# A change to a kernel

A Trainium2 kernel in raw Bass. Each change is traced through the code before it is run; then its result is given, and at the end why.

## The inputs

From the reference program:

~~~python
D_MODEL = 1024
BATCH = 1
SEQ = 1024
DEPTH = 1
DEC_BATCH = 8
DEC_SEQ = 1
PAST_LEN = 8192
PAGE_SIZE = 128
HGRN_HEADS = 4
HGRN_DK = 128
HGRN_DV = 128
HGRN_KEY_WIDTH = HGRN_HEADS * HGRN_DK
HGRN_VAL_WIDTH = HGRN_HEADS * HGRN_DV
CHUNK = 32
CONV_WIDTH = 512
CONV_K = 3
IN_WIDTH = 2 * HGRN_KEY_WIDTH + 2 * HGRN_VAL_WIDTH + 3 * CONV_WIDTH + 2 * D_MODEL
N_EXPERTS = 64
TOP_K = 8
N_GROUPS = 8
TOPK_GROUPS = 4
EXPERT_FF = 256
SHARED_FF = 256
ROUTED_SCALE = 2.5
MOE_BLOCK = 128
NORM_EPS = 1e-6
kernel_name = "hgrn2_shortconv_moe_adaln_decode_step"
_drawn_inputs = setup_inputs
def setup_inputs(seed: int = 0) -> dict:
    key = jax.random.key(seed)
    ks = jax.random.split(key, 32)
    nrm = lambda k, shape, scale: jax.random.normal(k, shape, jnp.float32) * scale
    D = D_MODEL
    return {
        "x_prompt": nrm(ks[0], (BATCH, SEQ, D), 1.0),
        "x_sample": nrm(ks[1], (DEC_BATCH, DEC_SEQ, D), 1.0),
        "state_hgrn": nrm(ks[2], (DEPTH, DEC_BATCH, HGRN_HEADS, HGRN_DK, HGRN_DV), 0.3),
        "state_conv": nrm(ks[3], (DEPTH, DEC_BATCH, CONV_K - 1, CONV_WIDTH), 1.0),
        "c_prompt": nrm(ks[4], (BATCH, D), 1.0),
        "c_sample": nrm(ks[5], (DEC_BATCH, D), 1.0),
        "w_ada": nrm(ks[6], (DEPTH, D, 6 * D), 0.5 * D ** -0.5),
        "b_ada": nrm(ks[7], (DEPTH, 6 * D), 0.02),
        "norm_mix_g": 1.0 + nrm(ks[8], (DEPTH, D), 0.02),
        "norm_ffn_g": 1.0 + nrm(ks[9], (DEPTH, D), 0.02),
        "w_in": nrm(ks[10], (DEPTH, D, IN_WIDTH), D ** -0.5),
        "lb_logits": nrm(ks[11], (DEPTH + 1, HGRN_KEY_WIDTH), 0.3),
        "hgrn_norm_g": 1.0 + nrm(ks[12], (DEPTH, HGRN_HEADS, HGRN_DV), 0.02),
        "conv_w": nrm(ks[13], (DEPTH, CONV_K, CONV_WIDTH), CONV_K ** -0.5),
        "conv_b": nrm(ks[14], (DEPTH, CONV_WIDTH), 0.02),
        "w_out_hgrn": nrm(ks[15], (DEPTH, HGRN_VAL_WIDTH, D), HGRN_VAL_WIDTH ** -0.5),
        "w_out_conv": nrm(ks[16], (DEPTH, CONV_WIDTH, D), CONV_WIDTH ** -0.5),
        "w_o": nrm(ks[17], (DEPTH, D, D), D ** -0.5),
        "w_router": nrm(ks[18], (DEPTH, D, N_EXPERTS), D ** -0.5),
        "router_bias": nrm(ks[19], (DEPTH, N_EXPERTS), 0.01),
        "w_exp_gate": nrm(ks[20], (DEPTH, N_EXPERTS, D, EXPERT_FF), D ** -0.5),
        "w_exp_up": nrm(ks[21], (DEPTH, N_EXPERTS, D, EXPERT_FF), D ** -0.5),
        "w_exp_down": nrm(ks[22], (DEPTH, N_EXPERTS, EXPERT_FF, D), EXPERT_FF ** -0.5),
        "w_sh_gate": nrm(ks[23], (DEPTH, D, SHARED_FF), D ** -0.5),
        "w_sh_up": nrm(ks[24], (DEPTH, D, SHARED_FF), D ** -0.5),
        "w_sh_down": nrm(ks[25], (DEPTH, SHARED_FF, D), SHARED_FF ** -0.5),
        "final_norm_g": 1.0 + nrm(ks[26], (D,), 0.02),
    }
def setup_inputs(seed=0):
    import zlib
    import numpy as np
    out = dict(_drawn_inputs(seed))
    spreads = {}
    factors = {'hgrn_norm_g': 6.661, 'conv_b': 5.257, 'final_norm_g': 2.766}
    for name, (base, spread) in spreads.items():
        noise = np.random.default_rng([zlib.crc32(name.encode()), seed]).standard_normal(out[name].shape)
        drawn = base * np.exp(spread * noise) if base else spread * noise
        out[name] = __import__('jax').numpy.asarray(drawn.astype(out[name].dtype))
    for name, factor in factors.items():
        out[name] = (out[name] * factor).astype(out[name].dtype)
    return out
~~~

## The kernel

This version passes the check below. Parts that the changes do not touch are left out, as marked.

~~~python
from contextlib import ExitStack
import numpy as np
import concourse.bass as bass
from concourse import mybir
ALU = mybir.AluOpType
# ... lines 6 to 11 stand in the diff
P = 128
D = 1024
KD = D // P
T = 1024
NS = 8
TT = T + NS
TILES = T // P + 1
PIECE = TT // 3
PIECES = TT // PIECE
H = 4
HK = 128
W = 512
CH = W // P
CHUNK = 32
CPG = P // CHUNK
GROUPS = T // P
E = 64
EG = 8
FF = 256
# ... lines 31 to 34 left out
ROWS = ROW0 + TT + P
# ... lines 36 to 42 left out
def rows_of(t):
    return P if t < TILES - 1 else NS
class Steps:
    def __init__(self, eng, sem):
        self.eng, self.sem, self.n, self.shift = eng, sem, 0, 0
# ... lines 48 to 52 left out
    def link(self, ins):
        self.run(ins)
        self.settle()
    def enter(self, i, per):
        self.at, self.per = self.n, per
        self.shift = i * per
    def leave(self, times):
        assert self.n - self.at == self.per, (self.n - self.at, self.per)
        self.shift = 0
        self.n = self.at + self.per * times
def layer(nc, a, o):
    with ExitStack() as top:
        stage = top.enter_context(ExitStack())
        held = []
        def sem(name):
            held.append(stage.enter_context(nc.semaphore(name)))
            return held[-1]
        def next_stage():
            with nc.Block() as block:
                @block.gpsimd
                def _(pool):
                    for s in held:
# ... lines 75 to 82 stand in the diff
        x2_d = nc.dram_tensor("x2_d", [TT, D], F32).ap()
        xe_d = nc.dram_tensor("xe_d", [ROWS, XW], F32).ap()
# ... lines 85 to 91 stand in the diff
            return x_p[t * P:(t + 1) * P, :] if t < TILES - 1 else x_s
# ... lines 93 to 108 stand in the diff
            ada_in = [sem(f"ada_in{i}") for i in range(3)]
            ident_ok, par_T, par_ok, c_ok, cT_ok, cT_cp = (
                sem(n) for n in ("ident_ok", "par_T", "par_ok", "c_ok", "cT_ok", "cT_cp"))
            mod_ps, mod_ok, modT_ps, modT_ok, mod_out = (
# ... lines 113 to 119 stand in the diff
            with nc.Block() as block:
                @block.sync
                def _(sp):
                    for at, src in ((O_G, a["norm_mix_g"].rearrange("l (k p) -> (l k) p", p=P)),
                                    (O_LB, a["lb_logits"].rearrange("l (k p) -> (l k) p", p=P)),
                                    (O_HG, a["hgrn_norm_g"].rearrange("l h p -> (l h) p")),
                                    (O_CW, a["conv_w"].rearrange("l j (k p) -> (l j k) p", p=P)),
                                    (O_CB, a["conv_b"].rearrange("l (k p) -> (l k) p", p=P))):
# ... lines 128 to 134 stand in the diff
                        sp.dma_start(wada[:, n % 3], ada_v[:, :, n * 512:(n + 1) * 512]).then_inc(ada_in[n % 3], 16)
                    sp.wait_ge(mod_ok, NADA)
                    sp.dma_start(mod_d, mod[:]).then_inc(mod_out, 16)
                    sp.wait_ge(mod_out, 16)
                @block.gpsimd
                def _(pool):
                    pool.memset(ident[:], 0.0).then_inc(pool1, 1)
                    pool.wait_ge(pool1, 1)
                    pool.affine_select(out=ident[:], in_=ident[:], compare_op=ALU.not_equal, fill=1.0, base=0,
                                       pattern=[[-1, P]], channel_multiplier=1).then_inc(ident_ok, 1)
                    pool.memset(eps[:], EPS).then_inc(ident_ok, 1)
                @block.scalar
                def _(act):
                    for t in range(TILES):
                        act.dma_start(xn[0:rows_of(t), t, :], x_rows(t)).then_inc(x_in, 16)
                    act.wait_ge(c_in, 32)
                    act.activation(c_rows[:], c_rows[:], ACT.Silu).then_inc(c_ok, 1)
                    act.wait_ge(x_in, 16 * TILES)
# ... lines 153 to 159 stand in the diff
                    act.activation(rstd[:, 0:TILES - 1], ssq[:, 0:TILES - 1], ACT.Sqrt, scale=1.0 / D,
                                   bias=eps[:, 0:1]).then_inc(sd_ok, 1)
                    act.activation(rstd[0:NS, TILES - 1:], ssq[0:NS, TILES - 1:], ACT.Sqrt, scale=1.0 / D,
                                   bias=eps[0:NS, 0:1]).then_inc(sd_ok, 1)
                    act.wait_ge(modT_ok, 1)
                    for k in range(KD):
# ... lines 166 to 171 stand in the diff
                    pe.wait_ge(par_in, 16 * 5)
                    pe.transpose(banks[0][:, 0:NPAR], par_rows[:], ident[0:NPAR, 0:NPAR]).then_inc(par_T, 1)
                    pe.wait_ge(c_ok, 1)
# ... lines 175 to 179 left out
                    def cond(n):
                        pe.wait_ge(ada_in[n % 3], 16 * (n // 3 + 1))
                        if n >= 2:
                            pe.wait_ge(mod_ok, n - 1)
                        for k in range(KD):
                            last = pe.matmul(banks[n % 2][0:NS + 1, :], cT[:, k, :], wada[:, n % 3, k, :],
                                             start=(k == 0), stop=(k == KD - 1))
                        last.then_inc(mod_ps, 1)
                    for n in range(4):
                        cond(n)
                    pe.wait_ge(mod_ok, 4)
                    for k in range(2 * KD):
                        last = pe.transpose(banks[2][:, k * (NS + 1):(k + 1) * (NS + 1)], mod[:, k * P:(k + 1) * P],
# ... lines 193 to 196 left out
                    for k in range(KD):
                        for half in range(2):
                            n = 2 * k + half
                            if n >= 4:
                                pe.wait_ge((hT_ok, hT_s_ok)[half], k - 1)
                            for j in range(4):
                                t = 4 * half + j
                                last = pe.transpose(banks[2 + n % 4][:, j * P:(j + 1) * P], xn[:, t, k * P:(k + 1) * P],
                                                    ident[:])
                            last.then_inc(xT_ps, 1)
                    for k in range(KD):
                        last = pe.transpose(banks[6][:, k * NS:(k + 1) * NS], xn[0:NS, TILES - 1, k * P:(k + 1) * P],
                                            ident[0:NS, 0:NS])
                    last.then_inc(xT_ps, 1)
                    for n in range(4, NADA):
                        cond(n)
                @block.vector
                def _(dve):
                    s = Steps(dve, dve1)
# ... lines 216 to 222 left out
                    for t in range(TILES):
                        r = rows_of(t)
                        dve.tensor_scalar(xn[0:r, t, :], xn[0:r, t, :], rstd[0:r, t:t + 1], None,
                                          ALU.mult).then_inc(xn_ok, 1)
# ... lines 227 to 233 stand in the diff
                    dve.wait_ge(modT_ps, 1)
                    s.run(dve.tensor_copy(modT[:, 0:KD].rearrange("p k c -> p (k c)"), banks[2][:, 0:KD * (NS + 1)]))
                    m = KD * (NS + 1)
                    s.link(dve.tensor_scalar(modT[:, KD:].rearrange("p k c -> p (k c)"), banks[2][:, m:2 * m], 1.0, None,
                                             ALU.add))
                    dve.tensor_tensor(modT[:, KD:], modT[:, KD:],
                                      par[:, O_G:O_G + KD].unsqueeze(2).to_broadcast([P, KD, NS + 1]),
                                      ALU.mult).then_inc(modT_ok, 1)
                    dve.wait_ge(modT_ok, 1)
                    for k in range(KD):
                        dve.wait_ge(xT_ps, 2 * k + 2)
                        dve.tensor_scalar(hT[:, k, 512:T], banks[2 + (2 * k + 1) % 4][:], modT[:, KD + k, NS:NS + 1],
                                          modT[:, k, NS:NS + 1], ALU.mult, ALU.add).then_inc(hT_s_ok, 1)
# ... lines 247 to 255 stand in the diff
            bT = sb("bT", [P, CH, TT], ctx=c2)
            with ExitStack() as c3:
                fT = sb("fT", [P, CH, TT], ctx=c3)
                cvT = sb("cvT", [P, CH, TT], ctx=c3)
# ... lines 260 to 266 stand in the diff
            mT = sb("mT", [P, KD, TT], ctx=c2)
            next_stage()
            merge(nc, a, sb, sem, banks, gates_d, qT, bT, mT)
            next_stage()
            output_and_norm(nc, a, sb, sem, banks, ident, eps, mod_d, x2_d, xe_d, x_rows, mT, hT)
        with ExitStack() as c5:
# ... lines 273 to 280 left out
            slot_in = [top.enter_context(nc.semaphore(f"slot_in{i}")) for i in range(RING)]
            routing(nc, a, sb, sem, banks, hT, xe_d, acc_d, posm, table, total, tok, idle, iota, wexp, slot_in)
            next_stage()
# ... lines 284 to 340 stand in the diff
            act.sem_inc(ps_read, NB)
            def take(dst, func, first):
                for c in range(CH):
                    for n in range(PIECES):
                        r = c * PIECES + n
                        act.wait_ge(ps_full, first + r + 1)
                        act.activation(dst[:, c, n * PIECE:(n + 1) * PIECE], banks[r % NB][:, 0:PIECE],
                                       func).then_inc(ps_read, 1)
            take(qT, ACT.Silu, 0)
            take(fT, ACT.Sigmoid, PER)
            for r in range(VPER):
# ... lines 352 to 377 stand in the diff
    with ExitStack() as ctx:
        onesm = sb("onesm", [P, P], ctx=ctx)
        wg = [sb(f"wg{j}", [P, KD, P], ctx=ctx) for j in range(2)]
        gst = sb("gst", [P, PIECES, PIECE], ctx=ctx)
        wg_in = [sem("wg_in0"), sem("wg_in1")]
        gate_ps, gate_read, gate_free = sem("gate_ps"), sem("gate_read"), sem("gate_free")
        gate_out = [sem(f"gate_out{n}") for n in range(PIECES)]
        def gate_product(pe, tile, j, n):
            if n == 0:
                pe.wait_ge(wg_in[j], 16 * (tile // 2) + 16)
            pe.wait_ge(gate_read, tile * PIECES + n + 1)
            for k in range(KD):
                last = pe.matmul(banks[7][:, 0:PIECE], wg[j][:, k, :], hT[:, k, n * PIECE:(n + 1) * PIECE],
                                 start=(k == 0), stop=(k == KD - 1))
            last.then_inc(gate_ps, 1)
        def load_gate(sp, tile, j):
            sp.dma_start(wg[j][:], w_in[:, :, bass.ds(tile * P + GA, P)]).then_inc(wg_in[j], 16)
        def take_gate(act, tile, n):
            act.wait_ge(gate_ps, tile * PIECES + n + 1)
            act.wait_ge(gate_free, tile * PIECES + n + 1)
            act.activation(gst[:, n, :], banks[7][:, 0:PIECE], ACT.Copy).then_inc(gate_read, 1)
        def store_gate(pool, tile):
            for n in range(PIECES):
                pool.wait_ge(gate_read, tile * PIECES + n + 2)
                pool.dma_start(gates_d[bass.ds(tile, 1), :, n * PIECE:(n + 1) * PIECE].rearrange("a p t -> p (a t)"),
                               gst[:, n, :]).then_inc(gate_out[n], 16)
            for n in range(PIECES):
                pool.wait_ge(gate_out[n], tile * 16 + 16)
                pool.sem_inc(gate_free, 1)
        chunks = ExitStack()
        tile = lambda name, shape, dt=F32: sb(name, shape, dt, chunks)
# ... lines 409 to 427 left out
        S = tile("S", [P, CPG + 1, W])
        names = ("mk_lb mk_ln mk_cum mk_exp mk_rest mk_exe mk_q mk_k mk_kT mk_kR mk_att mk_am mk_v mk_U mk_S "
                 "mk_o mk_oc mk_f mk_const").split()
# ... lines 431 to 434 left out
        passed = sem("mk_passed")
        att_b, kT_b, o_b = banks[4], banks[5], banks[6]
        PAIRS = GROUPS // 2
        def grp(x, g):
            return x[:, :, bass.ds(g * P, P)]
# ... lines 440 to 443 left out
        def groups(eng, prepare, finish, enter=None, leave=None):
            prepare(0, 0)
            with eng.Fori(0, PAIRS - 1) as i:
# ... lines 447 to 454 left out
        with nc.Block() as block:
            @block.gpsimd
            def _(pool):
# ... lines 458 to 473 left out
                pool.sem_inc(gate_read, 1)
                pool.sem_inc(gate_free, PIECES)
                with pool.Fori(0, GROUPS) as g:
                    store_gate(pool, g)
            @block.scalar
            def _(act):
# ... lines 480 to 483 left out
                def prepare(g, b, between=None):
                    act.activation(h3(lnf[:]), grp(fT, g), ACT.Ln).then_inc(ln_ok, 1)
# ... lines 486 to 492 left out
                def finish(g, b, ahead):
                    for j in range(CPG):
                        rows = slice(j * CHUNK, (j + 1) * CHUNK)
                        act.activation(vblk[rows, :, j, :], vv[rows, bass.ds(g, 1), :].rearrange(
                            "p a (h v) -> p (a h) v", h=H), ACT.Copy).then_inc(v_ok, 1)
                    act.wait_ge(kT_ps, g + 1)
                    act.activation(kendR[:], kT_b[:], ACT.Copy).then_inc(kR_ok, 1)
                    act.activation(vst[:], vv[:, bass.ds(g, 1), :].rearrange("p a n -> p (a n)"),
                                   ACT.Copy).then_inc(v_ok, 1)
# ... lines 502 to 505 left out
                    act.activation(grp(qT, g), h3(o_b[:]), ACT.Copy).then_inc(o_ok, 1)
                groups(act, prepare, finish)
            @block.vector
            def _(dve):
# ... lines 510 to 512 left out
                s.run(dve.tensor_tensor(lbt[:, 0, :], l0, lbt[:, 2, :], ALU.subtract))
                s.run(dve.tensor_tensor(lbt[:, 1, :], l1, lbt[:, 2, :], ALU.subtract))
                s.settle()
                dve.sem_inc(lb_ok, 1)
# ... lines 517 to 521 left out
                for h in range(H):
                    s.run(dve.tensor_scalar(fT[:, h, :], fT[:, h, :], omlb[:, h:h + 1], lb[:, h:h + 1], ALU.mult, ALU.add))
                s.settle()
                dve.sem_inc(f_ok, 1)
                dve.wait_ge(const_ok, 5)
                def prepare(g, b):
                    dve.wait_ge(ln_ok, g + 1)
                    dve.tensor_tensor_scan(cum[:], reset[:], lnf[:], 0.0, ALU.mult, ALU.add).then_inc(cum_ok, 1)
                    s.run(dve.tensor_scalar(h3(kk[:]), grp(fT, g), -1.0, 1.0, ALU.mult, ALU.add))
                    dve.wait_ge(cum_ok, g + 1)
                    c3 = cum[:].rearrange("p (c t) -> p c t", t=CHUNK)
                    dve.tensor_tensor(rest[:].rearrange("p (c t) -> p c t", t=CHUNK),
                                      c3[:, :, CHUNK - 1:CHUNK].to_broadcast([P, H * CPG, CHUNK]), c3,
                                      ALU.subtract).then_inc(rest_ok, 1)
# ... lines 536 to 541 left out
                    dve.sem_inc(qk_ok, 1)
# ... lines 543 to 545 left out
                def finish(g, b, ahead):
                    dve.wait_ge(att_ps, g + 1)
                    dve.sem_inc(passed, 1)
# ... lines 549 to 552 left out
                    for j in range(CPG):
                        for h in range(H):
                            at = slice(h * HK, (h + 1) * HK)
# ... lines 556 to 561 left out
                        if j >= CPG - 2:
                            dve.sem_inc(S_ok, 1)
                groups(dve, prepare, finish, lambda i: s.enter(i, 2 * (3 + CPG * H)), s.leave)
            @block.tensor
            def _(pe):
                for ahead_by_one in (am_ok, kR_ok, S_ok, o_ok, o_ps):
                    pe.sem_inc(ahead_by_one, 1)
                def prepare(g, b):
                    pe.wait_ge(qk_ok, g + 1)
                    pe.wait_ge(am_ok, g + 1)
                    for h in range(H):
                        at = slice(h * HK, (h + 1) * HK)
                        last = pe.matmul(att_b[:, at], kin[:, at], qin[:, b, at], start=True, stop=True)
                    last.then_inc(att_ps, 1)
                def finish(g, b, ahead):
                    pe.wait_ge(kend_ok, g + 1)
                    pe.wait_ge(kR_ok, g + 1)
                    for h in range(H):
                        at = slice(h * HK, (h + 1) * HK)
# ... lines 581 to 597 left out
                    for h in range(H):
                        at = slice(h * HK, (h + 1) * HK)
# ... lines 600 to 609 left out
            def _(sp):
                for j in range(2):
                    load_gate(sp, j, j)
                with sp.Fori(1, PAIRS + 1) as i:
                    for j in range(2):
                        sp.wait_ge(gate_ps, (2 * i + j - 1) * PIECES)
                        load_gate(sp, 2 * i + j, j)
                sp.wait_ge(S_ok, 2 * GROUPS + 1)
                sp.dma_start(o["hgrn_prompt"].rearrange("l b h d v -> d (l b h) v"),
                             S[:, 0, :].rearrange("p (h v) -> p h v", h=H)).then_inc(st_out, 16)
                sp.wait_ge(st_out, 16)
# ... lines 621 to 642 left out
        with nc.Block() as block:
            @block.sync
            def _(sp):
# ... lines 646 to 650 left out
                def next_weights(t):
                    sp.wait_ge(gate_ps, (t - 1) * PIECES)
# ... lines 653 to 674 left out
            def _(pool):
                pool.memset(sel[:], 0.0).then_inc(sel0, 1)
                pool.wait_ge(sel0, 1)
                pool.affine_select(out=sel[:], in_=sel[:], compare_op=ALU.not_equal, fill=1.0, base=0,
                                   pattern=[[-1, NS], [0, P]], channel_multiplier=1).then_inc(sel_ok, 1)
                with pool.Fori(GROUPS, 2 * GROUPS) as t:
                    store_gate(pool, t)
            @block.tensor
            def _(pe):
# ... lines 684 to 713 left out
                for r, (h, n) in enumerate(norm_items):
# ... lines 715 to 718 left out
                    pe.matmul(banks[5 + r % 2][:, 0:PIECE], onesm[:], sq[:, r % 2, :], start=True, stop=True).then_inc(ss_ps, 1)
            @block.scalar
            def _(act):
                act.wait_ge(cT_ps, 1)
                act.activation(cstT[:].rearrange("p c n -> p (c n)"), banks[3][:, 0:CH * 2 * NS], ACT.Copy).then_inc(cT_ok, 1)
                act.wait_ge(u_ps, 1)
                act.activation(cso[:], banks[4][0:NS + 2, :], ACT.Copy).then_inc(u_ok, 1)
# ... lines 726 to 729 left out
                act.activation(qT[:, :, T:], banks[2][:, 0:H * NS].rearrange("p (h b) -> p h b", h=H), ACT.Copy).then_inc(os_ok, 1)
# ... lines 731 to 733 left out
                for r, (h, n) in enumerate(norm_items):
                    at = slice(n * PIECE, (n + 1) * PIECE)
                    if r >= 2:
                        act.wait_ge(ss_ps, r - 1)
                    act.activation(sq[:, r % 2, :], qT[:, h, at], ACT.Square).then_inc(sq_ok, 1)
# ... lines 739 to 745 left out
            def _(dve):
# ... lines 747 to 781 left out
                for r, (h, n) in enumerate(norm_items):
                    at = slice(n * PIECE, (n + 1) * PIECE)
# ... lines 784 to 788 left out
                    dve.tensor_tensor(qT[:, h, at], qT[:, h, at], sd[:, r % 2, :], ALU.mult).then_inc(ya_ok, 1)
def merge(nc, a, sb, sem, banks, gates_d, yaT, ybT, mT):
    with ExitStack() as ctx:
# ... lines 792 to 797 left out
        with nc.Block() as block:
            @block.sync
            def _(sp):
                def load(t, j):
                    for x in range(2):
                        sp.dma_start(wo[j][:, x], out_w[x][:, :, bass.ds(t * P, P)]).then_inc(w_ok[j], 16)
                        sp.dma_start(gate[j][:, x, :], gates_d[bass.ds(t + x * KD, 1)].rearrange(
                            "a p t -> p (a t)")).then_inc(w_ok[j], 16)
                for j in range(2):
                    load(j, j)
                with sp.Fori(1, KD // 2) as i:
                    for j in range(2):
                        sp.wait_ge(free, (2 * i - 1 + j) * PIECES + 3)
                        load(2 * i + j, j)
            @block.tensor
            def _(pe):
                with pe.Fori(0, KD // 2) as i:
                    for r in range(2 * PIECES):
                        j, n = divmod(r, PIECES)
                        toks = slice(n * PIECE, (n + 1) * PIECE)
                        if n == 0:
                            pe.wait_ge(w_ok[j], 64 * i + 64)
                        pe.wait_ge(free, i * (2 * PIECES) + r + 1)
                        for x, y in enumerate((yaT, ybT)):
                            for k in range(CH):
                                last = pe.matmul(banks[2 * (r % 3) + x][:, 0:PIECE], wo[j][:, x, k, :], y[:, k, toks],
                                                 start=(k == 0), stop=(k == CH - 1))
                        last.then_inc(outs_ps, 1)
            @block.scalar
            def _(act):
                with act.Fori(0, KD // 2) as i:
                    for j in range(2):
                        act.wait_ge(w_ok[j], 64 * i + 64)
                        act.activation(gate[j][:], gate[j][:], ACT.Sigmoid).then_inc(gates_ok, 1)
            @block.vector
            def _(dve):
                dve.sem_inc(free, 3)
                with dve.Fori(0, KD // 2) as i:
                    for r in range(2 * PIECES):
                        j, n = divmod(r, PIECES)
                        toks = slice(n * PIECE, (n + 1) * PIECE)
                        done = i * (2 * PIECES) + r
                        if n == 0:
                            dve.wait_ge(gates_ok, 2 * i + j + 1)
                        dve.wait_ge(outs_ps, done + 1)
                        for x in range(2):
                            dve.tensor_tensor(part[:, r % 2, x, :], banks[2 * (r % 3) + x][:, 0:PIECE],
                                              gate[j][:, x, toks], ALU.mult).then_inc(part_ok, 1)
                        dve.wait_ge(part_ok, 2 * done + 2)
                        dve.tensor_tensor(mT[:, bass.ds(2 * i + j, 1), toks].rearrange("p a n -> p (a n)"),
                                          part[:, r % 2, 0, :], part[:, r % 2, 1, :], ALU.add).then_inc(free, 1)
def output_and_norm(nc, a, sb, sem, banks, ident, eps, mod_d, x2_d, xe_d, x_rows, mT, h2T):
    with ExitStack() as ctx:
        def tile(name, shape, dt=F32):
            return sb(name, shape, dt, ctx)
        wo = tile("wo", [P, KD, D])
        cond = tile("cond", [P, 3, D])
# ... lines 855 to 862 left out
        wo_in, cond_in, _, mm, x2_ok, sq_ok, sd_ok, h2_ok, _, tp, ev, a_ok = (sem("s4" + n) for n in names)
# ... lines 864 to 866 left out
        with nc.Block() as block:
            @block.sync
            def _(sp):
                sp.dma_start(wo[:], a["w_o"].rearrange("l (k p) n -> p (l k) n", p=P)).then_inc(wo_in, 16)
                for j, m in enumerate((2, 4, 3)):
                    sp.dma_start(cond[:, j, :], mod_d[NS:NS + 1, m * D:(m + 1) * D].to_broadcast([P, D])).then_inc(cond_in, 16)
                    sp.dma_start(cond_s[:, j, :], mod_d[0:NS, m * D:(m + 1) * D]).then_inc(cond_in, 16)
                sp.dma_start(gff[:], a["norm_ffn_g"].to_broadcast([P, D])).then_inc(cond_in, 16)
                for t in range(TILES):
                    r = rows_of(t)
                    sp.wait_ge(x2_ok, t + 1)
                    sp.dma_start(x2_d[t * P:t * P + r, :], x2[0:r, t % 2, :]).then_inc(stored[t % 2], 16)
                    sp.wait_ge(h2_ok, t + 1)
                    sp.dma_start(xe_d[ROW0 + t * P:ROW0 + t * P + r, 0:D], h2[0:r, t % 2, :]).then_inc(stored[t % 2], 16)
                for b in range(2):
                    sp.wait_ge(stored[b], 32 * ((TILES + 1 - b) // 2))
            @block.gpsimd
            def _(pool):
                for t in range(TILES):
                    if t >= 2:
                        pool.wait_ge(x2_ok, t - 1)
                    pool.dma_start(xt[0:rows_of(t), t % 2, :], x_rows(t)).then_inc(x_in[t % 2], 16)
# ... lines 889 to 915 left out
            def _(act):
                def square(t):
# ... lines 918 to 921 left out
                    act.activation(sqj[0:r, :], x2[0:r, t % 2, :], ACT.Square, accum_out=st[0:r, 0:1]).then_inc(sq_ok, 1)
                    act.wait_ge(sq_ok, t + 1)
                    act.activation(st[0:r, 1:2], st[0:r, 0:1], ACT.Sqrt, scale=1.0 / D, bias=eps[0:r, 0:1]).then_inc(sd_ok, 1)
                def take(t):
                    r = rows_of(t)
                    act.wait_ge(tp, t + 1)
                    for half in range(2):
                        act.activation(h2T[:, 4 * half:4 * half + 4, t * P:t * P + r],
                                       banks[4 + 2 * (t % 2) + half][:].rearrange("p (k n) -> p k n", n=P)[:, :, 0:r],
                                       ACT.Copy).then_inc(ev, 1)
# ... lines 932 to 935 left out
            def _(dve):
# ... lines 937 to 941 left out
                for t in range(TILES):
# ... lines 943 to 948 left out
                    for half in range(2):
                        at = slice(512 * half, 512 * half + 512)
# ... lines 951 to 960 left out
def routing(nc, a, sb, sem, banks, hT, xe_d, acc_d, posm, table, total, tok, idle, iota, wexp, slot_in):
    with ExitStack() as ctx:
        def tile(name, shape, dt=F32):
# ... lines 964 to 1004 left out
        with nc.Block() as block:
            @block.sync
            def _(sp):
                sp.dma_start(wr[:], a["w_router"].rearrange("l (k p) n -> p (l k) n", p=P)).then_inc(w_ok, 16)
                sp.dma_start(rb[:], a["router_bias"].to_broadcast([P, E])).then_inc(rb_ok, 16)
# ... lines 1010 to 1015 left out
                for c in range(2):
                    sp.dma_start(xe_d[0:ROW0, c * (XW // 2):(c + 1) * (XW // 2)], zero[0:ROW0, :]).then_inc(stored[2], 16)
                    sp.dma_start(acc_d[0:ROW0, c * (D // 2):(c + 1) * (D // 2)], zero[0:ROW0, 0:D // 2]).then_inc(stored[2], 16)
                    sp.dma_start(xe_d[ROW0 + TT:, c * (XW // 2):(c + 1) * (XW // 2)], zero[:]).then_inc(stored[2], 16)
# ... lines 1020 to 1031 left out
            def _(pool):
# ... lines 1033 to 1057 left out
                for r, (f, n) in enumerate(pieces):
                    pool.wait_ge(g_ok, 2 * r + 2)
                    at = hs[:, f, n * PIECE:(n + 1) * PIECE]
                    pool.tensor_tensor(at, at, sg[:, r % 2, :], ALU.mult).then_inc(h_ok, 1)
            CONST = 12
            @block.tensor
            def _(pe):
                pe.wait_ge(w_ok, 16)
                for t in range(TILES):
                    r = rows_of(t)
                    bank, at = (0, t * E) if t < 5 else (1, (t - 5) * E)
# ... lines 1069 to 1073 left out
                for r, (f, n) in enumerate(pieces):
                    toks = slice(n * PIECE, (n + 1) * PIECE)
# ... lines 1076 to 1109 left out
            def _(act):
# ... lines 1111 to 1115 left out
                for r, (f, n) in enumerate(pieces):
# ... lines 1117 to 1119 left out
                    act.activation(sg[:, r % 2, :], banks[2][:, 0:PIECE], ACT.Silu).then_inc(g_ok, 1)
                    act.activation(hs[:, f, n * PIECE:(n + 1) * PIECE], banks[3][:, 0:PIECE], ACT.Copy).then_inc(g_ok, 1)
                for t in range(TILES):
# ... lines 1123 to 1125 left out
                    for half in range(2):
                        act.wait_ge(d_ps, 2 * t + half + 1)
                        act.activation(ysh[0:r, t % 2, half * 512:(half + 1) * 512], banks[2 + half][0:r, :],
                                       ACT.Copy).then_inc(y_ok, 1)
            @block.vector
            def _(dve):
# ... lines 1132 to 1172 left out
                dve.sem_inc(wt_ok, 1)
# ... lines 1174 to 1211 left out
def experts(nc, a, sb, sem, banks, ident, xe_d, acc_d, posm, table, total, tok, idle, iota, wexp, slot_in):
    with ExitStack() as ctx:
        def tile(name, shape, dt=F32):
# ... lines 1215 to 1220 left out
        hT = tile("hTe", [P, FF // P, P])
# ... lines 1222 to 1232 left out
        passed = sem("s6passed")
# ... lines 1234 to 1255 left out
        with nc.Block() as block:
            @block.sync
            def _(sp):
# ... lines 1259 to 1262 left out
                def land(e, slot, round_):
                    sp.wait_ge(slot_in[slot], 48 * round_ + 48)
                    sp.sem_inc(w_ok, 1)
# ... lines 1266 to 1276 left out
            def _(pool):
# ... lines 1278 to 1280 left out
                for c in range(2):
                    pool.dma_start(acc_d[ROW0 + TT:, c * (D // 2):(c + 1) * (D // 2)], none[:]).then_inc(added, 16)
                def gather(j, b):
                    pool.wait_ge(ix_ok, j + 1)
                    pool.sem_inc(passed, 1)
                    pool.indirect_dma_start(out=xg[:, b, 0:XW], out_offset=None, in_=xe_d,
                                            in_offset=bass.IndirectOffsetOnAxis(ap=ix[b][:, 0:1], axis=0)).then_inc(gat[b], 16)
# ... lines 1288 to 1292 left out
                def block_of(i, b):
# ... lines 1294 to 1299 left out
                    pool.sem_inc(passed, 1)
# ... lines 1301 to 1308 left out
            def _(pe):
# ... lines 1310 to 1346 left out
                pe.sem_inc(ob_ok, 2)
                up(0, 0, entry(pe, 0, 0, E), entry(pe, 0, 1, (TILES - 1) * P))
                def block_of(i, b):
# ... lines 1350 to 1358 left out
                    pe.wait_ge(hT_ok, i + 1)
# ... lines 1360 to 1368 left out
            def _(act):
                def take(j, b):
                    act.wait_ge(x_tp, j + 1)
                    act.wait_ge(gu_ps, j - 1) if j is not 0 and j is not 1 else None
                    act.activation(xT[:, b, 0:4, :].rearrange("p k n -> p (k n)"), banks[1][:], ACT.Copy).then_inc(xT_ok, 1)
# ... lines 1374 to 1379 left out
                def block_of(i, b):
                    act.wait_ge(h_tp, i + 1)
                    act.activation(hT[:].rearrange("p f n -> p (f n)"), banks[3][:, 0:FF], ACT.Copy).then_inc(hT_ok, 1)
# ... lines 1383 to 1386 left out
                    act.activation(ob[:, b, 0:512], banks[4][:], ACT.Copy, scale=wcol[:, b:b + 1]).then_inc(ob_ok, 1)
# ... lines 1388 to 1451 left out
        def tile(name, shape, dt=F32):
# ... lines 1453 to 1469 left out
            def _(sp):
                sp.dma_start(g2[:], mod_d[NS:NS + 1, 5 * D:].to_broadcast([P, D])).then_inc(c_in, 16)
                sp.dma_start(g2s[:], mod_d[0:NS, 5 * D:]).then_inc(c_in, 16)
                sp.dma_start(fg[:], a["final_norm_g"].rearrange("(a n) -> a n", a=1).to_broadcast([P, D])).then_inc(c_in, 16)
                for t in range(TILES):
                    r = rows_of(t)
                    if t >= 4:
                        sp.wait_ge(y_ok, t - 3)
                    sp.dma_start(aa[0:r, t % 4, :], acc_d[ROW0 + t * P:ROW0 + t * P + r, :]).then_inc(t_in[t % 4], 16)
                    sp.dma_start(xx[0:r, t % 4, :], x2_d[t * P:t * P + r, :]).then_inc(t_in[t % 4], 16)
            @block.scalar
            def _(act):
                for t in range(TILES):
                    r = rows_of(t)
                    act.wait_ge(sum_ok, t + 1)
                    if t:
                        act.wait_ge(y_ok, t)
                    act.activation(sqj[0:r, :], aa[0:r, t % 4, :], ACT.Square, accum_out=st[0:r, 0:1]).then_inc(sq_ok, 1)
                    act.wait_ge(sq_ok, t + 1)
                    act.activation(st[0:r, 1:2], st[0:r, 0:1], ACT.Sqrt, scale=1.0 / D, bias=eps[0:r, 0:1]).then_inc(sd_ok, 1)
            @block.gpsimd
            def _(pool):
                for t in range(TILES):
                    r = rows_of(t)
                    pool.wait_ge(y_ok, t + 1)
                    pool.dma_start(y_p[t * P:(t + 1) * P, :] if t < TILES - 1 else y_s, yy[0:r, t % 2, :]).then_inc(out[t % 2], 16)
                for b in range(2):
                    pool.wait_ge(out[b], 16 * ((TILES + 1 - b) // 2))
            @block.vector
            def _(dve):
                s = Steps(dve, dve7)
                dve.wait_ge(c_in, 48)
                for t in range(TILES):
                    r = rows_of(t)
                    dve.wait_ge(t_in[t % 4], 32 * (t // 4 + 1))
                    acc = aa[0:r, t % 4, :]
                    s.link(dve.tensor_tensor(acc, acc, (g2 if t < TILES - 1 else g2s)[0:r, :], ALU.mult))
                    dve.tensor_tensor(acc, acc, xx[0:r, t % 4, :], ALU.add).then_inc(sum_ok, 1)
                    dve.wait_ge(sd_ok, t + 1)
                    s.link(dve.reciprocal(st[0:r, 2:3], st[0:r, 1:2]))
                    if t >= 2:
                        dve.wait_ge(out[t % 2], 16 * (t // 2))
                    dve.scalar_tensor_tensor(out=yy[0:r, t % 2, :], in0=acc, scalar=st[0:r, 2:3], in1=fg[0:r, :],
                                             op0=ALU.mult, op1=ALU.mult).then_inc(y_ok, 1)
# ... lines 1514 to 1527 left out
    for name, shape in _OUTS:
# ... lines 1529 to 1532 left out
~~~

## The check

Each version is built for the chip and then run in the instruction-level simulator with its race detector on. The run must end, and the outputs must be finite and agree with the reference within bounds. A version can fail by a data race, a semaphore race, a deadlock, NaN or inf, wrong values, a read of memory that it has not written, or a refusal by the build. The simulator fills memory that was never written with NaN and refuses most reads of bytes that still belong to an earlier tile. The race detector takes semaphore waits and drains, with what follows from them, as order. Queue order serves between TensorE's matmuls and transposes, except in the row-tile case below; on another engine it does not order a compute instruction's write after an earlier compute instruction's read, whatever the distance. It also counts as data races, when nothing orders them, two engines on one PSUM bank and 32-partition quadrant, reads included; two matmuls from different row tiles of one tiling mode into one bank and quadrant; and two Pool instructions in which different Q7 cores both read or both write the same 16 partitions, the cores being counted from each operand's start partition. A wait on an engine's compute instruction covers its earlier compute instructions. Most reads of SBUF or PSUM bytes last written under another tensor's name are refused, padding included.

## Change 1, to the kernel above

~~~diff
--- before.py
+++ after.py
@@ -6,6 +6,7 @@
 ACT = mybir.ActivationFunctionType
 AX = mybir.AxisListType
 F32 = mybir.dt.float32
+F32R = mybir.dt.float32r
 BF16 = mybir.dt.bfloat16
 I32 = mybir.dt.int32
 U32 = mybir.dt.uint32
@@ -75,8 +76,8 @@
                         pool.sem_clear(s)
             held.clear()
             stage.close()
-        def sb(name, shape, dt=F32, ctx=top):
-            return ctx.enter_context(nc.sbuf_tensor(name, shape, dt))
+        def sb(name, shape, dt=F32, ctx=top, side=None):
+            return ctx.enter_context(nc.sbuf_tensor(name, shape, dt, side=side))
         banks = [top.enter_context(nc.psum_tensor(f"bank{i}", [P, 512], F32)) for i in range(8)]
         mod_d = nc.dram_tensor("mod_d", [NS + 1, 6 * D], F32).ap()
         gates_d = nc.dram_tensor("gates_d", [2 * KD, P, TT], F32).ap()
@@ -85,7 +86,10 @@
         acc_d = nc.dram_tensor("acc_d", [ROWS, D], F32).ap()
         ident = sb("ident", [P, P])
         eps = sb("eps", [P, 1])
+        at = -(-nc.sbuf_base // 32) * 32
         hT = sb("hT", [P, KD, TT])
+        hT_hi = nc.alloc_sbuf_tensor_at("hT_hi", [P, KD, TT], F32R, offset=at)
+        assert nc.sbuf_base == at + KD * TT * 4
         x_p = a["x_prompt"].rearrange("b t d -> (b t) d")
         x_s = a["x_sample"].rearrange("b t d -> (b t) d")
         def x_rows(t):
@@ -93,16 +97,17 @@
         w_in = a["w_in"].rearrange("l (k p) n -> p (l k) n", p=P)
         NPAR = KD + 2 * CH + H + 3 * CH + CH
         par = sb("par", [P, NPAR])
+        split = top.enter_context(ExitStack())
+        hT_lo = sb("hT_lo", [P, KD, TT], F32R, split, "right")
         with ExitStack() as c1:
             par_rows = sb("par_rows", [NPAR, P], ctx=c1)
             c_rows = sb("c_rows", [NS + 1, D], ctx=c1)
             cT = sb("cT", [P, KD, NS + 1], ctx=c1)
             wada = sb("wada", [P, 3, KD, 512], ctx=c1)
-            bada = sb("bada", [NS + 1, 6 * D], ctx=c1)
             mod = sb("mod", [NS + 1, 6 * D], ctx=c1)
             modT = sb("modT", [P, 2 * KD, NS + 1], ctx=c1)
             xn = sb("xn", [P, TILES, D], ctx=c1)
-            junk = sb("junk", [P, D], ctx=c1)
+            high = sb("high", [P, 2, TT], F32R, c1)
             ssq = sb("ssq", [P, TILES], ctx=c1)
             rstd = sb("rstd", [P, TILES], ctx=c1)
             par_in, c_in, b_in, x_in = sem("par_in"), sem("c_in"), sem("b_in"), sem("x_in")
@@ -113,7 +118,8 @@
                 sem(n) for n in ("mod_ps", "mod_ok", "modT_ps", "modT_ok", "mod_out"))
             ssq_ok, sd_ok, xn_ok, xT_ps, hT_ok, hT_s_ok = (
                 sem(n) for n in ("ssq_ok", "sd_ok", "xn_ok", "xT_ps", "hT_ok", "hT_s_ok"))
-            dve1, pool1, act1 = sem("dve1"), sem("pool1"), sem("act1")
+            dve1, pool1 = sem("dve1"), sem("pool1")
+            hT_n_ok, high_ok, lo_ok, hi_ok = sem("hT_n_ok"), sem("high_ok"), sem("lo_ok"), sem("hi_ok")
             NADA = 6 * D // 512
             ada_v = a["w_ada"].rearrange("l (k p) n -> p (l k) n", p=P)
             O_G, O_LB, O_HG, O_CW, O_CB = 0, KD, KD + 2 * CH, KD + 2 * CH + H, KD + 2 * CH + H + 3 * CH
@@ -128,7 +134,7 @@
                         sp.dma_start(par_rows[at:at + src.shape[0], :], src).then_inc(par_in, 16)
                     sp.dma_start(c_rows[0:NS, :], a["c_sample"]).then_inc(c_in, 16)
                     sp.dma_start(c_rows[NS:NS + 1, :], a["c_prompt"]).then_inc(c_in, 16)
-                    sp.dma_start(bada[:], a["b_ada"].to_broadcast([NS + 1, 6 * D])).then_inc(b_in, 16)
+                    sp.dma_start(mod[:], a["b_ada"].to_broadcast([NS + 1, 6 * D])).then_inc(b_in, 16)
                     for n in range(NADA):
                         if n >= 3:
                             sp.wait_ge(mod_ps, n - 2)
@@ -153,7 +159,7 @@
                     for t in range(TILES):
                         if t:
                             act.wait_ge(ssq_ok, t)
-                        act.activation(junk[0:rows_of(t), :], xn[0:rows_of(t), t, :], ACT.Square,
+                        act.activation(high[0:rows_of(t), 0, 0:D], xn[0:rows_of(t), t, :], ACT.Square,
                                        accum_out=ssq[0:rows_of(t), t:t + 1]).then_inc(ssq_ok, 1)
                     act.wait_ge(ident_ok, 2)
                     act.wait_ge(ssq_ok, TILES)
@@ -166,6 +172,19 @@
                         act.wait_ge(xT_ps, 2 * k + 1)
                         act.activation(hT[:, k, 0:512], banks[2 + (2 * k) % 4][:], ACT.Identity,
                                        scale=modT[:, KD + k, NS:NS + 1], bias=modT[:, k, NS:NS + 1]).then_inc(hT_ok, 1)
+                    def high_part(k):
+                        act.wait_ge(lo_ok, k + 1)
+                        act.activation(hT_hi[:, k, :], high[:, k % 2, :], ACT.Copy).then_inc(hi_ok, 1)
+                    act.wait_ge(hT_n_ok, 1)
+                    for k in range(KD):
+                        if k >= 2:
+                            act.wait_ge(hi_ok, k - 1)
+                        else:
+                            act.wait_ge(hT_ok, KD)
+                        act.activation(high[:, k % 2, :], hT[:, k, :], ACT.Copy).then_inc(high_ok, 1)
+                        if k:
+                            high_part(k - 1)
+                    high_part(KD - 1)
                 @block.tensor
                 def _(pe):
                     pe.wait_ge(ident_ok, 1)
@@ -227,7 +246,7 @@
                     def cond(n):
                         dve.wait_ge(mod_ps, n + 1)
                         dve.tensor_tensor(mod[:, n * 512:(n + 1) * 512], banks[n % 2][0:NS + 1, :],
-                                          bada[:, n * 512:(n + 1) * 512], ALU.add).then_inc(mod_ok, 1)
+                                          mod[:, n * 512:(n + 1) * 512], ALU.add).then_inc(mod_ok, 1)
                     dve.wait_ge(b_in, 16)
                     for n in range(4):
                         cond(n)
@@ -247,9 +266,11 @@
                     dve.wait_ge(xT_ps, 2 * KD + 1)
                     s.link(dve.tensor_tensor(hT[:, :, T:], banks[6][:, 0:KD * NS].rearrange("p (k c) -> p k c", c=NS),
                                              modT[:, KD:, 0:NS], ALU.mult))
-                    s.link(dve.tensor_tensor(hT[:, :, T:], hT[:, :, T:], modT[:, 0:KD, 0:NS], ALU.add))
-                    for n in range(4, NADA):
-                        cond(n)
+                    dve.tensor_tensor(hT[:, :, T:], hT[:, :, T:], modT[:, 0:KD, 0:NS], ALU.add).then_inc(hT_n_ok, 1)
+                    for k in range(KD):
+                        dve.wait_ge(high_ok, k + 1)
+                        dve.tensor_tensor(hT_lo[:, k, :], hT[:, k, :], high[:, k % 2, :], ALU.subtract).then_inc(lo_ok, 1)
+                        cond(4 + k)
         with ExitStack() as c2:
             qT = sb("qT", [P, CH, TT], ctx=c2)
             gT = sb("gT", [P, CH, TT], ctx=c2)
@@ -260,7 +281,8 @@
                 vv = sb("vv", [P, TILES, W], ctx=c3)
                 with ExitStack() as c4:
                     next_stage()
-                    project_in(nc, a, c4, sb, sem, banks, w_in, hT, qT, fT, gT, bT, cvT, vv)
+                    project_in(nc, a, c4, sb, sem, banks, w_in, hT, hT_hi, hT_lo, qT, fT, gT, bT, cvT, vv)
+                split.close()
                 next_stage()
                 token_mixers(nc, a, o, sb, sem, banks, par, ident, eps, w_in, gates_d, hT, qT, fT, gT, bT, cvT, vv,
                              (O_LB, O_HG, O_CW, O_CB))
@@ -284,57 +306,67 @@
             experts(nc, a, sb, sem, banks, ident, xe_d, acc_d, posm, table, total, tok, idle, iota, wexp, slot_in)
         next_stage()
         final(nc, a, o, sb, sem, eps, mod_d, x2_d, acc_d)
-def project_in(nc, a, ctx, sb, sem, banks, w_in, hT, qT, fT, gT, bT, cvT, vv):
-    U = 2 * P
-    wA = sb("wA", [P, KD, U], ctx=ctx)
-    wB = sb("wB", [P, KD, U], ctx=ctx)
-    tmp = sb("vtmp", [P, 2, PIECE], ctx=ctx)
-    w_ready = [sem("winA"), sem("winB")]
-    w_used = sem("win_used")
-    ps_full, ps_read = sem("proj_full"), sem("proj_read")
-    tmp_ok, tmp_used = sem("vtmp_ok"), sem("vtmp_used")
-    bufs = (wA, wB)
-    PER = 2 * CH // 2 * PIECES
+def project_in(nc, a, ctx, sb, sem, banks, w_in, hT, hT_hi, hT_lo, qT, fT, gT, bT, cvT, vv):
+    raw = sb("w_raw", [P, KD, P], ctx=ctx)
+    w_hi = sb("w_hi", [P, CH, KD, P], F32R, ctx)
+    w_lo = sb("w_lo", [P, CH, KD, P], F32R, ctx)
+    raw_in, hi_ok, w_ready, w_used = (sem(n) for n in "raw_in w_hi_ok w_ready w_used".split())
+    passed = sem("w_passed")
+    ps_full, ps_read, whole = sem("proj_full"), sem("proj_read"), sem("whole")
+    PER = CH * PIECES
     VPER = 2 * TILES
     NB = 6
-    units = 7 * 2
+    PASSES = 7
     with nc.Block() as block:
         @block.sync
         def _(sp):
-            for j in range(2):
-                sp.dma_start(bufs[j][:], w_in[:, :, j * U:(j + 1) * U]).then_inc(w_ready[j], 16)
-            with sp.Fori(1, units // 2) as i:
-                for j in range(2):
-                    sp.wait_ge(w_used, 2 * i - 1 + j)
-                    sp.dma_start(bufs[j][:], w_in[:, :, bass.ds(i * (2 * U) + j * U, U)]).then_inc(w_ready[j], 16)
+            sp.dma_start(raw[:], w_in[:, :, 0:P]).then_inc(raw_in, 16)
+            with sp.Fori(1, PASSES * CH) as u:
+                sp.wait_ge(w_ready, u)
+                sp.dma_start(raw[:], w_in[:, :, bass.ds(u * P, P)]).then_inc(raw_in, 16)
+        @block.gpsimd
+        def _(pool):
+            with pool.Fori(0, PASSES) as i:
+                for c in range(CH):
+                    pool.wait_ge(raw_in, i * (16 * CH) + 16 * c + 16)
+                    pool.wait_ge(w_used, i * CH + c + 1)
+                    pool.sem_inc(passed, 1)
+                    pool.tensor_copy(w_hi[:, c], raw[:]).then_inc(hi_ok, 1)
         @block.tensor
         def _(pe):
+            pe.sem_inc(w_used, CH)
+            def terms(bank, stat_hi, stat_lo, mov_hi, mov_lo):
+                for k in range(KD):
+                    for x, (stat, mov) in enumerate(((stat_hi, mov_hi), (stat_hi, mov_lo), (stat_lo, mov_hi))):
+                        last = pe.matmul(bank, stat(k), mov(k), start=(k == 0 and x == 0), stop=(k == KD - 1 and x == 2))
+                return last
+            def used(n):
+                pe.matmul(banks[7][:, 0:2], w_hi[:, 0, 0, 0:P], w_hi[:, 0, 0, 0:2], start=True, stop=True).then_inc(w_used, n)
             def tensor_pass(i, first):
-                for j in range(2):
-                    pe.wait_ge(w_ready[j], 16 * i + 16)
-                    for c in range(2):
-                        for n in range(PIECES):
-                            r = (2 * j + c) * PIECES + n
-                            pe.wait_ge(ps_read, first + r + 1)
-                            for k in range(KD):
-                                last = pe.matmul(banks[r % NB][:, 0:PIECE], bufs[j][:, k, c * P:(c + 1) * P],
-                                                 hT[:, k, n * PIECE:(n + 1) * PIECE], start=(k == 0), stop=(k == KD - 1))
-                            last.then_inc(ps_full, 1)
-                    pe.matmul(banks[7][:, 0:1], bufs[j][:, 0, 0:P], bufs[j][:, 0, 0:1], start=True, stop=True).then_inc(w_used, 1)
+                for c in range(CH):
+                    pe.wait_ge(w_ready, i * CH + c + 1)
+                    for n in range(PIECES):
+                        r = c * PIECES + n
+                        toks = slice(n * PIECE, (n + 1) * PIECE)
+                        pe.wait_ge(ps_read, first + r + 1)
+                        terms(banks[r % NB][:, 0:PIECE], lambda k: w_hi[:, c, k, :], lambda k: w_lo[:, c, k, :],
+                              lambda k: hT_hi[:, k, toks], lambda k: hT_lo[:, k, toks]).then_inc(ps_full, 1)
+                    used(1)
             with pe.Fori(0, 2) as i:
                 tensor_pass(i, i * PER)
             for j in range(2):
-                pe.wait_ge(w_ready[j], 16 * 3)
+                pe.wait_ge(w_ready, 2 * CH + 2 * j + 2)
                 for t in range(TILES):
                     r = j * TILES + t
                     pe.wait_ge(ps_read, 2 * PER + r + 1)
                     m = rows_of(t)
-                    for k in range(KD):
-                        last = pe.matmul(banks[r % NB][0:m, 0:U], hT[:, k, t * P:t * P + m], bufs[j][:, k, :],
-                                         start=(k == 0), stop=(k == KD - 1))
-                    last.then_inc(ps_full, 1)
-                pe.matmul(banks[7][:, 0:1], bufs[j][:, 0, 0:P], bufs[j][:, 0, 0:1], start=True, stop=True).then_inc(w_used, 1)
-            with pe.Fori(3, 7) as i:
+                    toks = slice(t * P, t * P + m)
+                    terms(banks[r % NB][0:m, 0:2 * P].rearrange("p (c n) -> p c n", n=P),
+                          lambda k: hT_hi[:, k, toks], lambda k: hT_lo[:, k, toks],
+                          lambda k: w_hi[:, 2 * j:2 * j + 2, k, :],
+                          lambda k: w_lo[:, 2 * j:2 * j + 2, k, :]).then_inc(ps_full, 1)
+                used(2)
+            with pe.Fori(3, PASSES) as i:
                 tensor_pass(i, (i - 1) * PER + VPER)
         @block.scalar
         def _(act):
@@ -352,26 +384,25 @@
                 act.wait_ge(ps_full, 2 * PER + r + 1)
                 j, t = divmod(r, TILES)
                 m = rows_of(t)
-                act.activation(vv[0:m, t, j * U:(j + 1) * U], banks[r % NB][0:m, 0:U], ACT.Copy).then_inc(ps_read, 1)
+                act.activation(vv[0:m, t, j * 2 * P:(j + 1) * 2 * P], banks[r % NB][0:m, 0:2 * P],
+                               ACT.Copy).then_inc(ps_read, 1)
             take(gT, ACT.Silu, 2 * PER + VPER)
             take(bT, ACT.Copy, 3 * PER + VPER)
             take(cvT, ACT.Copy, 4 * PER + VPER)
-            for c in range(CH):
-                for n in range(PIECES):
-                    r = c * PIECES + n
-                    act.wait_ge(ps_full, 5 * PER + VPER + r + 1)
-                    if r >= 2:
-                        act.wait_ge(tmp_used, r - 1)
-                    act.activation(tmp[:, r % 2, :], banks[r % NB][:, 0:PIECE], ACT.Copy).then_inc(tmp_ok, 1)
-                    act.wait_ge(tmp_ok, r + 1)
-                    act.sem_inc(ps_read, 1)
         @block.vector
         def _(dve):
+            with dve.Fori(0, PASSES) as i:
+                for c in range(CH):
+                    dve.wait_ge(hi_ok, i * CH + c + 1)
+                    dve.tensor_tensor(w_lo[:, c], raw[:], w_hi[:, c], ALU.subtract).then_inc(w_ready, 1)
             for r in range(PER):
                 c, n = divmod(r, PIECES)
-                dve.wait_ge(tmp_ok, r + 1)
+                dve.wait_ge(ps_full, 5 * PER + VPER + r + 1)
+                dve.wait_ge(ps_read, 5 * PER + VPER + NB + r)
                 at = cvT[:, c, n * PIECE:(n + 1) * PIECE]
-                dve.tensor_tensor(at, at, tmp[:, r % 2, :], ALU.mult).then_inc(tmp_used, 1)
+                dve.tensor_tensor(at, at, banks[r % NB][:, 0:PIECE], ALU.mult).then_inc(ps_read, 1)
+            for k in range(KD):
+                dve.tensor_tensor(hT[:, k, :], hT_hi[:, k, :], hT_lo[:, k, :], ALU.add).then_inc(whole, 1)
 def token_mixers(nc, a, o, sb, sem, banks, par, ident, eps, w_in, gates_d, hT, qT, fT, gT, bT, cvT, vv, offsets):
     O_LB, O_HG, O_CW, O_CB = offsets
     GA = 7 * W
~~~

### Trace

1. Hunks in order.
- `F32R` is added. `sb` gains `side`.
- `hT_hi` (F32R, 8 x 1032) is placed at hT's own address. `hT_lo` is placed on the right, under `split`.
- c1 loses `bada` and `junk` and gains `high` [P,2,TT]. Sem `act1` goes; `hT_n_ok, high_ok, lo_ok, hi_ok` come.
- `b_ada` is loaded into `mod`. The Square output goes to `high[..,0,0:D]`.
- ACT gains the `high` / `high_part` loop. `cond` adds in place. DVE interleaves `hT_lo` with `cond(4 + k)`.
- project_in now takes hT_hi and hT_lo. One `raw` buffer feeds four slots each of `w_hi` and `w_lo`. Pool copies, DVE subtracts, PE runs three terms. `used` writes bank 7 and increments `w_used`.
- The last pass multiplies from PSUM on DVE, which also increments `ps_read`. hT is then rebuilt.

2. Space in bytes per partition. In project_in: ident 512, eps 32, hT 33024, par 160, hT_lo 33024, five [P,4,1032] tensors 82560, vv 18432, raw 4096, w_hi and w_lo 32768. The sum is 204608 against about 208 KiB, leaving about 8,200. In c1: 66752 of outer tensors plus about 124400, roughly 191 KB. Both fit. The assertion on `nc.sbuf_base` holds for KD*TT*4 = 33024, a multiple of 32.

3. Is `mod` safe in place? The DMA writes all of it before `dve.wait_ge(b_in, 16)`, and each cond touches its own 512 columns. The transposes read after `pe.wait_ge(mod_ok, 4)`, and the store waits for `mod_ok` at NADA = 12. DVE runs cond 0..3 and then 4..11, since KD = 8, so the count is met.

4. ACT/DVE split of hT. `act.wait_ge(hT_n_ok, 1)` covers DVE's columns 512:T and T:, because a wait on an engine's compute instruction covers its earlier compute instructions. `hT_ok` at KD covers ACT's own columns for k=0 and k=1.
- k=0: high(0) gives high_ok 1; DVE subtracts and gives lo_ok 1.
- k=1: high(1), then high_part(0) waits lo_ok 1 and overwrites hT[:,0] under the name hT_hi. DVE's read is done by then, and ACT's own read is ordered through high_ok and lo_ok.
- k=2: waits hi_ok 1 before reusing slot 0. Both readers of slot 0 are done.
- Last: high_part(7) waits lo_ok 8, reached on DVE's k=7 trip.
Does cond between the subtractions block? cond(4+k) needs mod_ps 5+k. PE issues that after its transposes, given mod_ok n-1, which DVE has already reached. There is no cycle.

5. The Square scratch in `high`: each write follows `ssq_ok` t, and ACT waits for TILES before going on, so high(0) overwrites it in order. The accumulator output ssq stays F32.

6. project_in, loads. SP overwrites raw for unit u after `w_ready` u. That increment is DVE's subtraction of unit u-1, which itself waited for Pool's copy through `hi_ok`. Both readers of raw are therefore finished. Pool waits raw_in 16u+16, one load in flight at a time, so the count is unambiguous.

7. Do slots of w_hi stay intact until PE has finished? `pe.sem_inc(w_used, CH)` makes 4, so Pool's waits 1..4 in pass 0 pass at once. Pass 1, c=0 waits `i * CH + c + 1` = 5 and raw_in 80. The load of unit 4 needs w_ready 4, which Pool and DVE reach without PE. The value 5 comes from `used(1)` after pass 0, c=0. The main products of c=0 are complete by then, so they are covered.

8. What does `used` itself read? `pe.matmul(banks[7][:, 0:2], w_hi[:, 0, 0, 0:P], w_hi[:, 0, 0, 0:2], ...)` always reads slot 0, whatever c is. In pass 0:
- c=0: used brings w_used to 5 and releases slot 0.
- Pool, at 5, runs `pool.tensor_copy(w_hi[:, c], raw[:])` with c=0, writing w_hi[:,0] for unit 4.
- PE goes on to c=1, waiting only w_ready 2 and ps_read. Its used(1) reads w_hi[:,0,0,:] again, and c=2 and c=3 do so too.
Can something order Pool's write against that second read? Pool waited only for w_used 5, before the read. PE's waits before it are `w_ready` 2 and ps_read up to 6, which ACT supplies; ps_read says nothing of Pool's unit 4, and w_ready 2 predates it. Neither side orders the other. Queue order holds only within PE. The architecture page of the Trainium skill says engines run in parallel and synchronize only through semaphores, so this is an unordered read and write of the same SBUF bytes.

9. Is this only a scheduling chance? On timing, c=1 runs 3 pieces of 24 matmuls of 344 columns, while Pool's copy starts as soon as w_used is 5. A detector that takes semaphore waits as order flags the pair whichever way it falls. The V pass repeats it: j=0's `used(2)` brings w_used from 12 to 14, freeing slots 0 and 1, and j=1's used reads slot 0 once more. The product lands in bank 7 and nobody uses it, so the outputs are not spoiled, but the access is still a race.

10. Remaining places. w_lo is written by DVE after hi_ok, itself after w_used for that slot, and `used` never reads w_lo, so it is safe. `ps_read` has two incrementers. DVE's first increment waits for 5*PER+VPER+NB, the full ACT total, and later ones wait for its own earlier increments, so the increments are ordered. DVE also waits ps_full before reading PSUM, one PSUM input per instruction, which is legal. Reading cvT is covered by that same wait on ACT's last take.

11. Rebuilding hT: DVE has waited for the last ps_full, which covers all reads of hT_hi and hT_lo in the products. Later readers use the name hT, last written as hT. The only PE work after that is `used`, on w_hi.

12. Operands: fp32r matmuls have widths 344, 256 and 2, all even; Pool, DVE and ACT write the F32R tensors as such; outputs fit one bank. No refusal is visible, though builder rules for F32R cannot be settled wholly from the printed lines.

13. Weighing: no build fault, deadlock or name fault was found, and the semaphore counts agree. One fault stands on every schedule, namely the fixed slot 0 in `used`, read after slot 0 has been released to Pool. The forecast is a data race on w_hi between PE and Pool, met in the first pass of project_in.

Verdict before the run: it fails with a data race (chance of passing: 5 in 100).

### Result

The version failed with a data race.

~~~text
RaceCondition: Single-core race (core 0)
READ(w_hi) without proper synchronization with prior op WRITE(w_hi) which is Pool instruction #13, but this READ is only synchronized with Pool instructions through #10.
Prior Instruction I-597 :  PL TensorCopy out=[dt.float32r@w_hi_set:[[4096, 128], [1, 1024]]] in=[dt.float32@w_raw_set:[[1024, 128], [1, 1024]]]  update:S[w_hi_ok]++1
Current Instruction I-805 :  PE Matmult out=[dt.float32@bank7_set:[[512, 128], [1, 2]]] in=[dt.float32r@w_hi_set:[[4096, 128], [1, 2]], dt.float32r@w_hi_set:[[4096, 128], [1, 128]]] start_tensor_calc=True stop_tensor_calc=True tile_size=(128, 128) tile_position=(0, 0)  update:S[w_used]++1
~~~

## Trying a fix

Step 8 found it. I-805, with its two-column moving operand, is the matmul in `used`; I-597, Pool #13, is a copy into `w_hi`, while PE is synchronized only through #10. `used` must read a slot it is releasing; step 9's `used(2)` needs the same.

~~~diff
--- before.py
+++ after.py
@@ -341,6 +341,6 @@
                         last = pe.matmul(bank, stat(k), mov(k), start=(k == 0 and x == 0), stop=(k == KD - 1 and x == 2))
                 return last
-            def used(n):
-                pe.matmul(banks[7][:, 0:2], w_hi[:, 0, 0, 0:P], w_hi[:, 0, 0, 0:2], start=True, stop=True).then_inc(w_used, n)
+            def used(n, c):
+                pe.matmul(banks[7][:, 0:2], w_hi[:, c, 0, 0:P], w_hi[:, c, 0, 0:2], start=True, stop=True).then_inc(w_used, n)
             def tensor_pass(i, first):
                 for c in range(CH):
@@ -352,5 +352,5 @@
                         terms(banks[r % NB][:, 0:PIECE], lambda k: w_hi[:, c, k, :], lambda k: w_lo[:, c, k, :],
                               lambda k: hT_hi[:, k, toks], lambda k: hT_lo[:, k, toks]).then_inc(ps_full, 1)
-                    used(1)
+                    used(1, c)
             with pe.Fori(0, 2) as i:
                 tensor_pass(i, i * PER)
@@ -366,5 +366,5 @@
                           lambda k: w_hi[:, 2 * j:2 * j + 2, k, :],
                           lambda k: w_lo[:, 2 * j:2 * j + 2, k, :]).then_inc(ps_full, 1)
-                used(2)
+                used(2, 2 * j)
             with pe.Fori(3, PASSES) as i:
                 tensor_pass(i, (i - 1) * PER + VPER)
~~~

Each `used` now reads a slot that Pool may overwrite only after that matmul's own increment, in the tensor passes and in both halves of the V pass. The slot is already covered by the preceding `w_ready` wait. Counts and space are unchanged. The stop came inside `project_in`, so the rebuild of `hT` and later stages under the new layout remain untested; that is the main risk left. Chance of passing: 82 in 100.

The patched version passed the check.

The pass confirms that the patch cures the fault: each `used` reads a slot that its own increment releases, so no order is added and no overlap or part of the change is given up. It also clears the later stages that the forecast left untested, under the check, though the patched version was not run on a chip. The V-pass hunk was not tested alone, and no other printed place needs the same mend. The `must` before the patch is too strict: an operand already filled, which no engine may overwrite before that matmul's own increment, would also have served.

## Why change 1 failed

The deciding rule, that only semaphore waits and drains, with what follows from them, order two engines, comes from the check's text. Before the change the dummy product read `bufs[j]`, the very buffer that it released.

On a chip the overlap is real, but the product goes to bank 7 unused, and the printed gate products there begin with `start=(k == 0)`. The outputs would therefore not be harmed; not run.

The trace in hindsight. The forecast before the change's run was right. Step 8 decided it, by setting the fixed slot 0 in `used` against the release at `w_used` 5. The recount agrees: 4 plus 1 gives 5, and in the V pass j=0's `used(2)` takes 12 to 14. The patched version's pass, with only `used` and its calls altered, also settles step 12's doubt about F32R operands under the build, the space in step 2, and the handovers in steps 4, 6, 10 and 11 under the simulator. Step 9's V-pass repeat belongs to the same fault, and `used(2, 2 * j)` removes it. Step 9's remark on timing leaves out that Pool's copy also waits for `raw_in` 80, which step 7 gives; the forecast does not rest on it.

To carry over. When one buffer becomes several slots released in turn, check that a dummy instruction carrying the release reads no slot that an earlier increment has already handed back; a slot that it releases itself is safe.
